# A change to a kernel

A Trainium2 kernel in raw Bass. Each change is traced through the code before it is run; then its result is given, and at the end why.

## The inputs

From the reference program:

~~~python
D_MODEL = 1024
BATCH = 1
SEQ = 1024
DEPTH = 1
DEC_BATCH = 1
DEC_SEQ = 512
PAST_LEN = 128
PLE_DIM = 256
ATTN_WIDTH = D_MODEL // 2
LRU_WIDTH = D_MODEL - ATTN_WIDTH
N_HEADS = 8
HEAD_V = ATTN_WIDTH // N_HEADS
HEAD_QK = HEAD_V // 2
ATTN_SCALE = HEAD_QK ** -0.5
Q_BLOCK = 128
N_BUCKETS = 32
MAX_DIST = 128
LRU_BLOCKS = 8
LRU_BW = LRU_WIDTH // LRU_BLOCKS
LRU_C = 8.0
CONV_W = 4
CONV_LEFT = 2
IN_COLS = 4 * ATTN_WIDTH + 2 * LRU_WIDTH
EPS = 1e-6
kernel_name = "hybrid_diffattn_rglru_encoder"
_drawn_inputs = setup_inputs
def setup_inputs(seed: int = 0) -> dict:
    key = jax.random.key(seed)
    ks = jax.random.split(key, 32)
    f32 = jnp.float32
    nrm = lambda k, s, sc: jax.random.normal(k, s, f32) * sc
    a0 = jax.random.uniform(ks[20], (DEPTH, 2, LRU_WIDTH), f32, 0.9, 0.999)
    s0 = a0 ** (1.0 / LRU_C)
    lru_lambda = jnp.log(s0) - jnp.log1p(-s0)
    return {
        "x_prompt": nrm(ks[0], (BATCH, SEQ, D_MODEL), 1.0),
        "x_sample": nrm(ks[1], (DEC_BATCH, DEC_SEQ, D_MODEL), 1.0),
        "p_prompt": nrm(ks[2], (DEPTH, BATCH, SEQ, PLE_DIM), 1.0),
        "p_sample": nrm(ks[3], (DEPTH, DEC_BATCH, DEC_SEQ, PLE_DIM), 1.0),
        "g_norm": 1.0 + nrm(ks[4], (DEPTH, D_MODEL), 0.02),
        "w_in": nrm(ks[5], (DEPTH, D_MODEL, IN_COLS), D_MODEL ** -0.5),
        "q_norm": 1.0 + nrm(ks[6], (DEPTH, HEAD_QK), 0.02),
        "k_norm": 1.0 + nrm(ks[7], (DEPTH, HEAD_QK), 0.02),
        "lam_q1": nrm(ks[8], (DEPTH, HEAD_QK), 0.1),
        "lam_k1": nrm(ks[9], (DEPTH, HEAD_QK), 0.1),
        "lam_q2": nrm(ks[10], (DEPTH, HEAD_QK), 0.1),
        "lam_k2": nrm(ks[11], (DEPTH, HEAD_QK), 0.1),
        "sub_norm": 1.0 + nrm(ks[12], (DEPTH, HEAD_V), 0.02),
        "rel_bias": nrm(ks[13], (N_BUCKETS, N_HEADS), 0.5),
        "conv_w": nrm(ks[14], (DEPTH, CONV_W, LRU_WIDTH), CONV_W ** -0.5),
        "conv_b": nrm(ks[15], (DEPTH, LRU_WIDTH), 0.01),
        "w_a": nrm(ks[16], (DEPTH, 2, LRU_BLOCKS, LRU_BW, LRU_BW), LRU_BW ** -0.5),
        "b_a": nrm(ks[17], (DEPTH, 2, LRU_WIDTH), 0.1),
        "w_x": nrm(ks[18], (DEPTH, 2, LRU_BLOCKS, LRU_BW, LRU_BW), LRU_BW ** -0.5),
        "b_x": nrm(ks[19], (DEPTH, 2, LRU_WIDTH), 0.1),
        "lru_lambda": lru_lambda,
        "w_out": nrm(ks[21], (DEPTH, ATTN_WIDTH + LRU_WIDTH, D_MODEL), (ATTN_WIDTH + LRU_WIDTH) ** -0.5),
        "w_ple": nrm(ks[22], (DEPTH, PLE_DIM, D_MODEL), PLE_DIM ** -0.5),
        "w_pg": nrm(ks[23], (DEPTH, D_MODEL, D_MODEL), D_MODEL ** -0.5),
        "g_ple": 1.0 + nrm(ks[24], (DEPTH, D_MODEL), 0.02),
    }
def setup_inputs(seed=0):
    import zlib
    import numpy as np
    out = dict(_drawn_inputs(seed))
    spreads = {}
    factors = {'g_norm': 4.446,
     'q_norm': 8.0,
     'k_norm': 8.0,
     'lam_q1': 5.955,
     'lam_k1': 8.0,
     'lam_q2': 2.747,
     'lam_k2': 4.581,
     'sub_norm': 31.708,
     'b_a': 7.87,
     'b_x': 6.099,
     'g_ple': 34.016,
     'conv_b': 5.393}
    for name, (base, spread) in spreads.items():
        noise = np.random.default_rng([zlib.crc32(name.encode()), seed]).standard_normal(out[name].shape)
        drawn = base * np.exp(spread * noise) if base else spread * noise
        out[name] = __import__('jax').numpy.asarray(drawn.astype(out[name].dtype))
    for name, factor in factors.items():
        out[name] = (out[name] * factor).astype(out[name].dtype)
    return out
~~~

## The kernel

This version passes the check below. Parts that the changes do not touch are left out, as marked.

~~~python
from contextlib import ExitStack
import numpy as np
import concourse.bass as bass
from concourse import mybir
F32 = mybir.dt.float32
F32R = mybir.dt.float32r
ALU = mybir.AluOpType
ACT = mybir.ActivationFunctionType
AX = mybir.AxisListType
ds = bass.ds
P = 128
D = 1024
KC = D // P
LONG, SHORT = 1024, 512
# ... lines 15 to 17 left out
HEADS, HV, HQ = 8, 64, 32
A = HEADS * HV
W = D - A
LC = W // P
# ... lines 22 to 24 left out
ATTN_SCALE = HQ ** -0.5
LAM_INIT = 0.8 - 0.6 * 1.0
LRU_C = 8.0
# ... lines 28 to 43 left out
def encoder_layer(nc, x, p_in, g_norm, w_in, norms, lams, rel_bias, onehot, chan, w_a, w_x,
                  w_out, w_ple, w_pg, g_ple, out):
    ctx = ExitStack()
    def sem(name):
        return ctx.enter_context(nc.semaphore(name))
# ... lines 49 to 56 left out
    with ctx:
        def sb(name, shape, dt=F32, at=ctx):
            return at.enter_context(nc.sbuf_tensor(name, shape, dt))
        def psum(name, shape, dt=F32, at=ctx):
            return at.enter_context(nc.psum_tensor(name, shape, dt))
        ident = sb("ident", [P, P])
        neghalf = sb("neghalf", [P, 16])
        norm_sb = sb("norm_sb", [P, 4])
        gains = sb("gains", [P, 4])
        chan_sb = sb("chan_sb", [P, LC, 11])
        rate = sb("rate", [P, LC, 2])
        nrate = sb("nrate", [P, LC, 2])
        neglam = sb("neglam", [P, 1])
# ... lines 70 to 97 left out
        lam_w = sb("lam_w", [P, 3, 2 * HQ], F32, ph1a)
# ... lines 99 to 105 left out
        Y = sb("Y", [P, YLEN], F32, ph1b)
# ... lines 107 to 113 left out
        ph1b.close()
        phase1.close()
        wo_hi = sb("wo_hi", [P, KC, D], F32R)
        wo_lo = sb("wo_lo", [P, KC, D], F32R)
# ... lines 118 to 124 stand in the diff
        phase2 = ExitStack()
# ... lines 126 to 132 stand in the diff
        long_["K"] = sb("Ks", [P, 2, 2, LONG], F32R, phase2)
        long_["O"] = sb("O_", [P, LONG // P, A], F32, phase2)
        phase2.close()
        wg_hi = sb("wg_hi", [P, KC, D], F32R)
        wg_lo = sb("wg_lo", [P, KC, D], F32R)
        phase2s = ExitStack()
        short = {}
        short["bias"] = sb("biasT_s", [P, 2, bias_width(SHORT)], F32, phase2s)
        short["Q"] = sb("Qs_s", [P, 2, 2, SHORT], F32R, phase2s)
# ... lines 142 to 149 stand in the diff
        WS_HI, WS_LO = {0: wo_hi, 1: wg_hi}, {0: wo_lo, 1: wg_lo}
        phase3 = ExitStack()
        mr = sb("mr", [P, KC, P], F32, phase3)
        h_sb = sb("h_sb", [P, 2, D], F32, phase3)
        o_in = sb("o_in", [P, 2, A], F32, phase3)
        O_sq = sb("O_sq", [P, A], F32, phase3)
        O_n = sb("O_n", [P, A], F32, phase3)
        Gt = sb("Gt", [P, 4, P], F32, phase3)
        sso = sb("sso", [P, HEADS], F32, phase3)
        mso = sb("mso", [P, HEADS], F32, phase3)
        rso = sb("rso", [P, HEADS], F32, phase3)
# ... lines 161 to 183 left out
        s_ps = psum("s_ps", [P, 2, LONG], F32, pp2)
        w_ps = psum("w_ps", [P, LONG // P, P], F32, pp2)
        o_ps = psum("o_ps", [P, 2, 512], F32, pp2)
        pp2.close()
        pp3 = ExitStack()
        h_ps = psum("h_ps", [P, 2, 512], F32, pp3)
        t_ps = psum("t_ps", [P, KC, P], F32, pp3)
        g_ps = psum("g_ps", [P, 2, 512], F32, pp3)
# ... lines 192 to 200 stand in the diff
        wA_in = [sem(f"wA_in{s}") for s in range(3)]
        wAhi_done = sem("wAhi_done"); wAlo_done = sem("wAlo_done")
        z_mm = sem("z_mm"); z_sig = sem("z_sig"); z_evac = sem("z_evac"); z_out = [sem(f"z_out{s}") for s in range(NB)]
        wB_in = [sem(f"wB_in{s}") for s in range(4)]
        wBhi_done = sem("wBhi_done"); wBlo_done = [sem("wBlo_gp"), sem("wBlo_dve")]; wB_used = sem("wB_used")
        qkv_mm = sem("qkv_mm"); q_sq = sem("q_sq"); q_red = sem("q_red"); q_ms = sem("q_ms")
        q_rs = sem("q_rs"); qn_done = sem("qn_done"); qT_done = sem("qT_done")
        qhi_done = sem("qhi_done"); qlo_done = sem("qlo_done")
        qh_out = [sem(f"qh_out{s}") for s in range(2)]
        v_evac = sem("v_evac"); v_out = [sem(f"v_out{s}") for s in range(2)]
        lru_x_in = sem("lru_x_in"); lru_g_in = sem("lru_g_in"); gate_w_in = sem("gate_w_in")
        lru_clear = sem("lru_clear"); gate_w_clear = sem("gate_w_clear")
        conv_step = sem("conv_step"); y_done = sem("y_done"); gate_mm = sem("gate_mm")
        sig_done = sem("sig_done"); a_done = sem("a_done"); th_done = sem("th_done"); asq_done = sem("asq_done")
        m_done = sem("m_done"); sqrt_done = sem("sqrt_done"); iy_done = sem("iy_done")
        b_done = sem("b_done"); scan_done = sem("scan_done"); sum_done = sem("sum_done")
        lru_done = sem("lru_done"); lru_out = sem("lru_out")
        phase_over = sem("phase_over")
        passed = sem("passed")
        def apart(eng):
            eng.sem_inc(passed, 1)
        def all_reach(eng, phase):
            eng.drain().then_inc(phase_over, 1)
            eng.wait_ge(phase_over, 5 * phase)
        AT = []
        for q in range(2):
# ... lines 227 to 232 stand in the diff
        fin = {k: sem(f"f_{k}") for k in (
            "o_in0", "o_in1", "o_sq", "o_red", "o_ms", "o_rs", "o_norm", "o_tr",
            "g_in", "mixed", "m_in", "m_hi", "m_lo", "p_in", "p_tr", "p_hi", "p_lo", "x_in0", "x_in1", "gp_in",
# ... lines 236 to 241 left out
        def gate_chunk(c, e, last):
            return LASTM + e if last else 3 * c + 2 + e
        def z_row(m):
            return m + 1 if isinstance(m, int) and m >= LASTM else m
        def line_bank(b):
            return (qT_ps[0:HEADS, b, :, :].rearrange("p a b -> p (a b)") if b < 2 else
                    (uT_ps, b_ps)[b - 2][0:HEADS, 2, :])
        UNITS = {0: (LONG, 0), 1: (SHORT, LONG)}
        @block.sync
        def _(sp):
# ... lines 252 to 371 left out
            def load_bias(q, i, hh):
                n_tok, _ = UNITS[q]
# ... lines 374 to 376 left out
            def load_stack(q, i, hh):
                n_tok, first = UNITS[q]
                for part in range(2):
                    for tile, which, at in ((BUF[q]["Q"], 0, 2 * part), (BUF[q]["Q"], 0, 2 * part + 1),
                                            (BUF[q]["K"], 1, part), (BUF[q]["K"], 1, 2 + part)):
                        sp.dma_start(tile[HQ * at:HQ * at + HQ, hh, :, :].bitcast(F32),
# ... lines 383 to 385 left out
                                     ).then_inc(AT[q][f"stack_in{hh}"], 16)
            for t in range(NT):
                if t == 3:
# ... lines 389 to 391 left out
                    for hh in range(2):
                        load_stack(0, 0, hh)
# ... lines 394 to 397 left out
            for b in range(NB):
                sp.wait_ge(z_out[b], 16 * 12 + 16)
            sp.wait_ge(line_out, 16)
# ... lines 401 to 407 stand in the diff
            for q in range(2):
                n_tok, first = UNITS[q]
                nq = n_tok // P
                a = AT[q]
                B = BUF[q]
                if q:
                    sp.wait_ge(AT[0]["s_mm"], 4 * (LONG // P) + 2 * HEADS * (LONG // P))
                    sp.wait_ge(AT[0]["sb_done"], 4 * (LONG // P) + 2 * HEADS * (LONG // P))
# ... lines 416 to 418 left out
                sp.dma_start(B["V"][:], v_tok[first:first + n_tok, :].rearrange("(t p) c -> p t c", p=P)
# ... lines 420 to 506 left out
        def _(gp):
# ... lines 508 to 559 left out
            for q in range(2):
                n_tok, first = UNITS[q]
                nq = n_tok // P
                a = AT[q]
                B = BUF[q]
                gp.sem_inc(a["w_gp"], 2)
                half = n_tok // 2
                def combine(n, s, r):
                    gp.wait_ge(a["rr_done"], n + 1)
                    gp.wait_ge(a["wT_done"], n + 1)
                    apart(gp)
                    gp.tensor_tensor(B["W"][:, s, half:n_tok], B["E"][:, r, 1, half:n_tok],
                                     ratio[:, s:s + 1].to_broadcast([P, n_tok - half]), ALU.mult).then_inc(a["scaled"], 1)
                    gp.wait_ge(a["scaled"], n + 1)
                    gp.tensor_tensor(B["W"][:, s, half:n_tok], B["W"][:, s, half:n_tok], B["E"][:, r, 0, half:n_tok],
                                     ALU.add).then_inc(a["w_gp"], 1)
                def heads(i):
                    for l in range(2 * nq):
                        combine(2 * nq * i + l, l % 2, l % 4)
# ... lines 579 to 614 left out
        def _(act):
# ... lines 616 to 622 left out
            def split_u(n, s):
                act.wait_ge(uT_done, 2 + n + 1)
                apart(act)
                act.activation(u_hi[:, :, ds(n * P, P)], uT_slot(s).rearrange("p (k t) -> p k t", t=P),
                               ACT.Copy).then_inc(uhi_done, 1)
            def wA_hi_part(m, s, turn):
                act.wait_ge(wA_in[s], 16 * turn + 16)
                act.wait_ge(z_mm, 3 * m + 3)
                act.activation(wA_hi[:, s, :, :], wA_raw[:, s, :, :], ACT.Copy).then_inc(wAhi_done, 1)
            for n in range(3):
                square_x(n, n, 0)
            with act.Fori(0, NT // 4 - 1) as i:
# ... lines 635 to 641 left out
                    square_x(n + 3, (n + 3) % 4, (n + 3) // 4)
            act.wait_ge(line_ps, 1)
            for b in range(4):
# ... lines 645 to 651 stand in the diff
                act.wait_ge(wB_in[k % 4], 32 * g + 16 * (k // 4) + 16)
                if k < KC - 1:
                    act.wait_ge(wB_used, (KC - 1) * g + k + 1)
                else:
                    act.wait_ge(qkv_mm, 1 + NT * g)
                act.activation(wB_hi[:, k, :], wB_raw[:, k % 4, :], ACT.Copy).then_inc(wBhi_done, 1)
            def sig(c, e, mat, dst):
# ... lines 659 to 665 left out
                bias = chan_sb[:, ds(c, 1), col:col + 1].rearrange("p a b -> p (a b)")
                apart(act)
                act.activation(dst[:, 0:LONG], gate_ps[:, 0:2, :].rearrange("p a b -> p (a b)"), ACT.Sigmoid,
                               bias=bias)
                act.activation(dst[:, YS:YS + SHORT], gate_ps[:, 2, :], ACT.Sigmoid, bias=bias).then_inc(sig_done, 1)
# ... lines 671 to 675 left out
            def decays(c, e):
# ... lines 677 to 679 left out
                act.activation(A_[:], R_[:], ACT.Exp,
                               scale=nrate[:, ds(c, 1), e:e + 1].rearrange("p a b -> p (a b)")
# ... lines 682 to 685 left out
                act.activation(TH[:], R_[:], ACT.Tanh,
                               scale=rate[:, ds(c, 1), e:e + 1].rearrange("p a b -> p (a b)")
# ... lines 688 to 728 left out
            with act.Fori(0, 2) as g:
                for t in range(NT + 2):
# ... lines 731 to 739 left out
                    if t >= 2:
# ... lines 741 to 744 left out
                        apart(act)
                        act.activation(qh[:, t % 2, :, :], qT_ps[:, t % 2, :, :], ACT.Copy,
                                       scale=gain).then_inc(qhi_done, 1)
            for t in range(NT):
# ... lines 749 to 752 left out
                act.activation(sq_junk[:, t % 2, :], b_ps[:, t % 3, :], ACT.Copy).then_inc(v_evac, 1)
            all_reach(act, 1)
            for q in range(2):
                n_tok, first = UNITS[q]
                nq = n_tok // P
                a = AT[q]
# ... lines 759 to 803 stand in the diff
            def mix_high(n):
                act.wait_ge(fin["m_in"], 16 * n + 16)
                act.wait_ge(fin["mixed"], 1 + n + 1)
                if not isinstance(n, int) or n > 0:
                    act.wait_ge(fin["h_mm"], n)
                act.activation(m_hi[:], mr[:], ACT.Copy).then_inc(fin["m_hi"], 1)
            mix_high(0)
            for j in range(4):
                act.wait_ge(ws_in[j % 2], 16 * (16 + j // 2) + 16)
                act.activation(wp_hi[:, j // 2, (j % 2) * 512:(j % 2) * 512 + 512], wraw[:, j % 2, :], ACT.Copy
                               ).then_inc(ws_hi_done, 1)
            mix_high(1)
            def tail(n, s):
                act.wait_ge(fin["h_tr"], n + 1)
                act.activation(h_hi[:], t_ps[:], ACT.Copy).then_inc(fin["h_hi"], 1)
# ... lines 819 to 834 left out
        def _(dve):
# ... lines 836 to 852 left out
            def normalise(n, s):
                dve.wait_ge(x_rs, n + 1)
                dve.wait_ge(uT_done, n + 1)
                dve.scalar_tensor_tensor(out=u_tok[:, s % 2, :], in0=x_sb[:, s, :], scalar=rsx[:, s:s + 1], in1=gnB[:],
                                         op0=ALU.mult, op1=ALU.mult).then_inc(u_done, 1)
            def u_low(n, s):
                dve.wait_ge(uhi_done, n + 1)
                dve.tensor_tensor(u_lo[:, :, ds(n * P, P)], uT_slot(s).rearrange("p (k t) -> p k t", t=P),
                                  u_hi[:, :, ds(n * P, P)].bitcast(F32), ALU.subtract).then_inc(ulo_done, 1)
            normalise(0, 0)
            with dve.Fori(0, NT // 4 - 1) as i:
                for l in range(4):
                    normalise(4 * i + l + 1, (l + 1) % 4)
                    u_low(4 * i + l, l % 2)
            for n in range(NT - 4, NT):
                if n + 1 < NT:
# ... lines 869 to 877 stand in the diff
                              ).then_inc(lam_dot, 1)
# ... lines 879 to 885 stand in the diff
            link(dve.tensor_tensor(spv[0], spv[1], spv[3], ALU.mult))
            link(dve.tensor_tensor(spv[1], spv[0], spv[0], ALU.mult))
            link(dve.tensor_scalar(spv[2], spv[1], 1.0 / 17, 1.0 / 15, ALU.mult, ALU.add))
            for odd in (13, 11, 9, 7, 5, 3, 1):
                link(dve.tensor_tensor(spv[3], spv[2], spv[1], ALU.mult))
                link(dve.tensor_scalar(spv[2], spv[3], 1.0 / odd, None, ALU.add))
# ... lines 892 to 902 stand in the diff
            for a, b in ((0, 2), (2 + LONG, 5 + LONG), (XPAD - 1, XPAD)):
                dve.memset(XP[:, a:b], 0.0)
            dve.memset(R_[:, GAP0:GAP1], 0.0)
            dve.memset(G_[:, GAP0:GAP1], 0.0)
            dve.memset(I_[:, GAP0:GAP1], 0.0).then_inc(lru_clear, 1)
            def z_copy(m, b):
                dve.wait_ge(z_mm, 9 + 3 * m + b + 1)
                dve.wait_ge(z_out[b], 16 * m + 16)
                apart(dve)
# ... lines 912 to 914 left out
            def conv_taps(c, taps_of):
                taps = chan_sb[:, ds(c, 1), :].rearrange("p a b -> p (a b)")
# ... lines 917 to 989 left out
            with dve.Fori(0, 2) as g:
                for t in range(NT + 2):
# ... lines 992 to 999 left out
                    if 1 <= t <= NT:
# ... lines 1001 to 1003 left out
                        dve.tensor_tensor(qn[:, o, :].rearrange("p (a b) -> p a b", b=HQ),
                                          b_ps[:, (t - 1) % 3, :].rearrange("p (a b) -> p a b", b=HQ),
                                          rsq[:, o, :].unsqueeze(2).to_broadcast([P, 16, HQ]),
                                          ALU.mult).then_inc(qn_done, 1)
                    if t >= 2:
# ... lines 1009 to 1011 left out
                        dve.scalar_tensor_tensor(out=ql[:, s, :, :].rearrange("p a b -> p (a b)"),
                                                 in0=qT_ps[:, s, :, :].rearrange("p a b -> p (a b)"), scalar=gain,
                                                 in1=qh[:, s, :, :].rearrange("p a b -> p (a b)").bitcast(F32),
                                                 op0=ALU.mult, op1=ALU.subtract).then_inc(qlo_done, 1)
# ... lines 1016 to 1019 left out
            dve.sem_inc(ws_lo_done, 2)
            for q in range(2):
                n_tok, first = UNITS[q]
                nq = n_tok // P
                a = AT[q]
                dve.sem_inc(a["sb_done"], 4 * nq)
# ... lines 1026 to 1092 stand in the diff
            dve.sem_inc(fin["h_lo"], 1)
            dve.sem_inc(fin["e_done"], 1)
            def o_normalise(n, s, i):
                dve.wait_ge(fin[f"o_in{s}"], 16 * i + 16)
                dve.tensor_tensor(O_sq[:], o_in[:, s, :], o_in[:, s, :], ALU.mult).then_inc(fin["o_sq"], 1)
                dve.wait_ge(fin["o_sq"], n + 1)
                dve.tensor_reduce(sso[:], O_sq[:].rearrange("p (a b) -> p a b", b=HV), AX.X, ALU.add
                                  ).then_inc(fin["o_red"], 1)
                dve.wait_ge(fin["o_rs"], n + 1)
                if not isinstance(n, int) or n > 0:
                    dve.wait_ge(fin["o_tr"], n)
                dve.tensor_tensor(O_n[:].rearrange("p (a b) -> p a b", b=HV),
                                  o_in[:, s, :].rearrange("p (a b) -> p a b", b=HV),
                                  rso[:].unsqueeze(2).to_broadcast([P, HEADS, HV]), ALU.mult
                                  ).then_inc(fin["o_norm"], 1)
            def o_gate(n):
                dve.wait_ge(fin["o_tr"], n + 1)
# ... lines 1110 to 1156 left out
        def _(pe):
# ... lines 1158 to 1164 left out
            def product(dst, pairs, before=None):
                n = len(pairs)
                for k, (sh, sl, mh, ml) in enumerate(pairs):
# ... lines 1168 to 1171 left out
                    mm = pe.matmul(dst, sl, mh, start=False, stop=k == n - 1)
                return mm
            def transpose_u(n, s):
                pe.wait_ge(u_done, 4 + n + 1)
                pe.wait_ge(ulo_done, n + 1)
                for k in range(KC):
                    mm = pe.transpose(uT_slot(s)[:, k * P:(k + 1) * P], u_tok[:, s, k * P:(k + 1) * P], ident[:])
# ... lines 1179 to 1183 left out
            for b in range(4):
                mm = pe.matmul(line_bank(b), rb_sb[:], oh_sb[:, b * 512:(b + 1) * 512], start=True, stop=True)
# ... lines 1186 to 1200 left out
            def gate(c, e, mat):
# ... lines 1202 to 1206 left out
                for b, at in enumerate((0, 512, YS)):
                    mm = pe.matmul(gate_ps[:, b, :], gate_w[:, 2 * e + mat, :], Y[:, at:at + 512],
# ... lines 1209 to 1227 left out
            def qkv_tile(g, t, ring):
# ... lines 1229 to 1234 left out
                for k in range(KC):
# ... lines 1236 to 1239 left out
                    mm = pe.matmul(dst, u_lo[:, k, c], wB_hi[:, k, :], start=False, stop=k == n - 1)
# ... lines 1241 to 1244 left out
            with pe.Fori(0, 2) as g:
                for t in range(NT + 2):
                    if t < NT:
                        qkv_tile(g, t, lambda: pe.wait_ge(qn_done, 12 * g + t + 1))
                    if t >= 2:
# ... lines 1250 to 1252 left out
                        for c in range(4):
                            mm = pe.transpose(qT_ps[:, t % 2, c, :], qn[:, t % 2, c * P:(c + 1) * P], ident[:])
                        mm.then_inc(qT_done, 1)
# ... lines 1256 to 1259 left out
            for q in range(2):
                n_tok, first = UNITS[q]
                nq = n_tok // P
                a = AT[q]
# ... lines 1264 to 1316 stand in the diff
                    mm = pe.transpose(t_ps[:, c, :], O_n[:, c * P:(c + 1) * P], ident[:])
                mm.then_inc(fin["o_tr"], 1)
            def mix_product(n):
                pe.wait_ge(fin["m_lo"], 1 + n + 1)
                pe.wait_ge(fin["h_done"], 1 + n)
                for b in range(2):
                    c = slice(b * 512, (b + 1) * 512)
                    mm = product(h_ps[:, b, :], [(m_hi[:, k, :], m_lo[:, k, :], wo_hi[:, k, c], wo_lo[:, k, c])
                                                 for k in range(KC)])
                mm.then_inc(fin["h_mm"], 1)
            def tail(n, s):
                known = isinstance(n, int)
# ... lines 1329 to 1332 left out
                for k in range(KC):
                    mm = pe.transpose(t_ps[:, k, :], h_sb[:, s, k * P:(k + 1) * P], ident[:])
# ... lines 1335 to 1342 left out
                for k in range(PC):
                    mm = pe.transpose(e_ps[:, 0, k * P:(k + 1) * P], p_sb[:, k * P:(k + 1) * P], ident[:])
                mm.then_inc(fin["p_tr"], 1)
                def gate_product():
                    pe.wait_ge(fin["h_lo"], 1 + n + 1)
                    pe.wait_ge(fin["sig"], n + 1)
                    for b in range(2):
                        c = slice(b * 512, (b + 1) * 512)
                        mm = product(g_ps[:, b, :], [(h_hi[:, k, :], h_lo[:, k, :], wg_hi[:, k, c], wg_lo[:, k, c])
                                                     for k in range(KC)])
                    mm.then_inc(fin["g_mm"], 1)
                def embedding_product():
                    pe.wait_ge(ws_lo_done, 2 + 36)
                    pe.wait_ge(fin["p_lo"], n + 1)
                    for b in range(2):
                        c = slice(b * 512, (b + 1) * 512)
                        mm = product(e_ps[:, b, :], [(p_hi[:, k, :], p_lo[:, k, :], wp_hi[:, k, c], wp_lo[:, k, c])
# ... lines 1360 to 1379 left out
def kernel(**inputs):
# ... lines 1381 to 1392 left out
    arrays_in = {
# ... lines 1394 to 1403 left out
        "w_x": g["w_x"][0],
        "w_out": g["w_out"][0],
        "w_ple": g["w_ple"][0],
        "w_pg": g["w_pg"][0],
        "g_ple": g["g_ple"][0],
    }
    nc = bacc.Bacc("TRN2", target_bir_lowering=False, num_devices=1)
    feed, args = {}, []
    for name, a in arrays_in.items():
        a = np.ascontiguousarray(a)
        feed["in_" + name] = a
        args.append(nc.dram_tensor("in_" + name, a.shape, mybir.dt.from_np(a.dtype), kind="ExternalInput").ap())
    out = nc.dram_tensor("out_y", (T, D), F32, kind="ExternalOutput").ap()
    encoder_layer(nc, *args, out)
    y = run(nc, [feed], core_ids=[0]).results[0]["out_y"]
    return y[None, :LONG], y[None, LONG:]
~~~

## The check

Each version is built for the chip and then run in the instruction-level simulator with its race detector on. The run must end, and the outputs must be finite and agree with the reference within bounds. A version can fail by a data race, a semaphore race, a deadlock, NaN or inf, wrong values, a read of memory that it has not written, or a refusal by the build. The simulator fills memory that was never written with NaN and refuses most reads of bytes that still belong to an earlier tile. The race detector takes semaphore waits and drains, with what follows from them, as order. Queue order serves between TensorE's matmuls and transposes, except in the row-tile case below; on another engine it does not order a compute instruction's write after an earlier compute instruction's read, whatever the distance. It also counts as data races, when nothing orders them, two engines on one PSUM bank and 32-partition quadrant, reads included; two matmuls from different row tiles of one tiling mode into one bank and quadrant; and two Pool instructions in which different Q7 cores both read or both write the same 16 partitions, the cores being counted from each operand's start partition. A wait on an engine's compute instruction covers its earlier compute instructions. Most reads of SBUF or PSUM bytes last written under another tensor's name are refused, padding included.

## Change 1, to the kernel above

~~~diff
--- before.py
+++ after.py
@@ -118,7 +118,8 @@
         wraw = sb("wraw", [P, 2, 512])
         nmax = sb("nmax", [P, 4, 2])
         sums = sb("sums", [P, 4, 2])
-        rsum = sb("rsum", [P, 4, 2])
+        rsum = sb("rsum", [P, 16, 2])
+        oT_sb = sb("oT_sb", [P, 512])
         ratio = sb("ratio", [P, 2])
         def bias_width(n):
             return n - 1 + n - P + 1
@@ -126,7 +127,7 @@
         long_ = {}
         long_["E"] = sb("E_", [P, 4, 2, LONG], F32, phase2)
         long_["V"] = sb("V", [P, LONG // P, A], F32, phase2)
-        long_["WT"] = sb("WT", [P, 2, LONG // P, P], F32, phase2)
+        long_["WT"] = sb("WT", [P, 4, LONG // P, P], F32, phase2)
         long_["W"] = sb("Wd", [P, 2, LONG], F32, phase2)
         long_["bias"] = sb("biasT", [P, 2, bias_width(LONG)], F32, phase2)
         long_["Q"] = sb("Qs", [P, 2, 2, LONG], F32R, phase2)
@@ -142,8 +143,8 @@
         short["K"] = sb("Ks_s", [P, 2, 2, SHORT], F32R, phase2s)
         short["V"] = sb("V_s", [P, SHORT // P, A], F32, phase2s)
         short["E"] = sb("E_s", [P, 4, 2, SHORT], F32, phase2s)
-        short["O"] = sb("O_s", [P, LONG // P, A], F32, phase2s)[:, 0:SHORT // P, :]
-        short["WT"] = sb("WT_s", [P, 2, SHORT // P, P], F32, phase2s)
+        short["O"] = sb("O_s", [P, SHORT // P, A], F32, phase2s)
+        short["WT"] = sb("WT_s", [P, 4, SHORT // P, P], F32, phase2s)
         short["W"] = sb("Wd_s", [P, 2, SHORT], F32, phase2s)
         phase2s.close()
         BUF = {0: long_, 1: short}
@@ -192,9 +193,9 @@
         e_ps = psum("e_ps", [P, 2, 512], F32, pp3)
         pp3.close()
         const_in = sem("const_in"); gnB_in = sem("gnB_in"); oh_in = sem("oh_in")
-        ident_done = sem("ident_done"); const_done = sem("const_done"); chain = sem("chain")
+        ident_done = sem("ident_done"); chain = sem("chain")
         line_ps = sem("line_ps"); line_sb = sem("line_sb"); line_out = sem("line_out")
-        lam_exp = sem("lam_exp"); lam_dot = sem("lam_dot"); sp_exp = sem("sp_exp"); sp_abs = sem("sp_abs")
+        lam_exp = sem("lam_exp"); lam_dot = sem("lam_dot"); sp_exp = sem("sp_exp");
         x_in = [sem(f"x_in{s}") for s in range(4)]
         x_sq = sem("x_sq"); x_ms = sem("x_ms"); x_rs = sem("x_rs"); u_done = sem("u_done")
         uT_done = sem("uT_done"); uhi_done = sem("uhi_done"); ulo_done = sem("ulo_done")
@@ -227,6 +228,7 @@
             AT.append({k: sem(f"{k}_{q}") for k in (
                 "stack_in0", "stack_in1", "v_in", "bias_in0", "bias_in1", "s_mm", "sb_done", "e_done", "r_done",
                 "rr_done", "scaled", "w_gp", "w_dve", "wT_done", "wt_done", "o_mm", "o_done")})
+        oT_done = sem("oT_done"); o_tr = sem("o_tr")
         o_stored = sem("o_stored")
         ws_in = [sem(f"ws_in{s}") for s in range(2)]
         ws_hi_done = sem("ws_hi_done"); ws_lo_done = sem("ws_lo_done")
@@ -401,7 +403,7 @@
             all_reach(sp, 1)
             def store_o(q, i):
                 n_tok, first = UNITS[q]
-                sp.wait_ge(AT[q]["o_done"], 2 + 2 * (n_tok // P) * (i + 1))
+                sp.wait_ge(AT[q]["o_done"], 2 * (i + 1))
                 apart(sp)
                 sp.dma_start(o_tok[first:first + n_tok, ds(2 * HV * i, 2 * HV)].rearrange("(t p) c -> p t c", p=P),
                              BUF[q]["O"][:, 0:n_tok // P, ds(2 * HV * i, 2 * HV)]).then_inc(o_stored, 16)
@@ -645,7 +647,7 @@
                 act.activation(line_st[:, b * 512:(b + 1) * 512], line_bank(b), ACT.Copy).then_inc(line_sb, 1)
             act.wait_ge(lam_dot, 1)
             act.activation(lam_w[:, 2, 0:2], lam_w[:, 1, 0:2], ACT.Exp).then_inc(lam_exp, 1)
-            act.wait_ge(sp_abs, 1)
+            act.wait_ge(lam_dot, 2)
             act.activation(sp_w[:, 1, :], sp_w[:, 0, :], ACT.Exp, scale=-1.0).then_inc(sp_exp, 1)
             wA_hi_part(1, 1, 0)
             def wB_hi_part(g, k):
@@ -759,45 +761,42 @@
                 act.sem_inc(a["e_done"], 2)
                 B = BUF[q]
                 act.sem_inc(a["wt_done"], 1)
-                act.sem_inc(a["o_done"], 2)
+                steps = HEADS * nq
                 def exps(n, r, c):
                     act.wait_ge(a["sb_done"], 4 * nq + 2 * n + c + 1)
                     act.activation(B["E"][:, r, c, 0:n_tok], B["E"][:, r, c, 0:n_tok], ACT.Exp, bias=nmax[:, r, c:c + 1],
                                    scale=-1.0, accum_out=sums[:, r, c:c + 1]).then_inc(a["e_done"], 1)
-                def weights_out(n, s):
+                def weights_out(n):
                     act.wait_ge(a["wT_done"], 2 + n + 1)
-                    act.wait_ge(a["o_mm"], n + 1)
-                    act.activation(B["WT"][:, s, 0:nq, :], w_ps[:, 0:nq, :], ACT.Copy).then_inc(a["wt_done"], 1)
-                def o_out(n, s, qt, head):
-                    act.wait_ge(a["o_mm"], 2 + n + 1)
-                    apart(act)
-                    act.activation(B["O"][:, qt, ds(head * HV, HV)], o_ps[:, s, 0:HV], ACT.Copy,
-                                   scale=rsum[:, qt % 4, 0:1]).then_inc(a["o_done"], 1)
-                def heads(i, last):
-                    for l in range(2 * nq):
-                        n = 2 * nq * i + l
-                        if not (last and l + 3 >= 2 * nq):
-                            exps(n + 3, (l + 3) % 4, 0)
-                            exps(n + 3, (l + 3) % 4, 1)
-                        if not (last and l + 1 >= 2 * nq):
-                            weights_out(n + 1, (l + 1) % 2)
-                        for b in ([l - 1] if l else []) + ([l] if l == 2 * nq - 1 else []):
-                            o_out(2 * nq * i + b, b % 2, b % nq, 2 * i + b // nq)
-                        if l % (nq // 2) == 1:
-                            j = l // (nq // 2)
-                            act.wait_ge(ws_in[j % 2], 16 * (8 * q + 2 * i + j // 2) + 16)
-                            apart(act)
-                            act.activation(WS_HI[q][:, ds(2 * i + j // 2, 1), (j % 2) * 512:(j % 2) * 512 + 512],
-                                           wraw[:, j % 2:j % 2 + 1, :], ACT.Copy).then_inc(ws_hi_done, 1)
+                    if n >= 4:
+                        act.wait_ge(a["o_mm"], (n - 4) // 2 + 1)
+                    act.activation(B["WT"][:, n % 4, 0:nq, :], w_ps[:, 0:nq, :], ACT.Copy).then_inc(a["wt_done"], 1)
+                def heads_out(head):
+                    act.wait_ge(a["o_mm"], (head + 1) * nq // 2)
+                    if q or head:
+                        act.wait_ge(o_tr, HEADS * q + head)
+                    act.activation(oT_sb[:, 0:nq * HV], o_ps[:, 0, 0:nq * HV], ACT.Copy).then_inc(oT_done, 1)
+                def split_weights(l, i):
+                    j = l // (nq // 2)
+                    act.wait_ge(ws_in[j % 2], 16 * (8 * q + 2 * i + j // 2) + 16)
+                    act.activation(WS_HI[q][:, 2 * i + j // 2, (j % 2) * 512:(j % 2) * 512 + 512],
+                                   wraw[:, j % 2, :], ACT.Copy).then_inc(ws_hi_done, 1)
                 for n in range(3):
                     for c in range(2):
                         exps(n, n, c)
-                weights_out(0, 0)
-                if q:
-                    act.wait_ge(o_stored, 16 * (HEADS // 2))
-                with act.Fori(0, HEADS // 2 - 1) as i:
-                    heads(i, False)
-                heads(HEADS // 2 - 1, True)
+                weights_out(0)
+                for n in range(steps):
+                    i, l = n // (2 * nq), n % (2 * nq)
+                    if n + 3 < steps:
+                        exps(n + 3, (n + 3) % 4, 0)
+                        exps(n + 3, (n + 3) % 4, 1)
+                    if n + 1 < steps:
+                        weights_out(n + 1)
+                    if n % nq == 0 and n > 0:
+                        heads_out(n // nq - 1)
+                    if l % (nq // 2) == 1:
+                        split_weights(l, i)
+                heads_out(HEADS - 1)
             all_reach(act, 2)
             act.sem_inc(fin["sig"], 1)
             act.sem_inc(fin["esq"], 1)
@@ -869,9 +868,9 @@
                     normalise(n + 1, (n + 1) % 4)
                 u_low(n, n % 2)
             dve.wait_ge(const_in, 48)
-            dve.tensor_scalar(gains[:, 0:1], norm_sb[:, 0:1], ATTN_SCALE, None, ALU.mult).then_inc(const_done, 1)
-            dve.tensor_copy(gains[:, 1:2], norm_sb[:, 1:2]).then_inc(const_done, 1)
-            dve.tensor_scalar(gains[:, 2:3], norm_sb[:, 2:3], 1.0 - LAM_INIT, None, ALU.mult).then_inc(const_done, 1)
+            dve.tensor_scalar(gains[:, 0:1], norm_sb[:, 0:1], ATTN_SCALE, None, ALU.mult)
+            dve.tensor_copy(gains[:, 1:2], norm_sb[:, 1:2])
+            dve.tensor_scalar(gains[:, 2:3], norm_sb[:, 2:3], 1.0 - LAM_INIT, None, ALU.mult)
             link(dve.tensor_tensor(lam_w[:, 0, :].rearrange("p (a b) -> p a b", a=2), lam_sb[:, 0:4:2, :],
                                    lam_sb[:, 1:4:2, :], ALU.mult))
             dve.tensor_reduce(lam_w[:, 1, 0:2], lam_w[:, 0, :].rearrange("p (a b) -> p a b", a=2), AX.X, ALU.add
@@ -879,7 +878,7 @@
             lv = chan_sb[:, :, 9:11]
             spv = [sp_w[:, j, :].rearrange("p (a b) -> p a b", b=2) for j in range(4)]
             link(dve.tensor_scalar(spv[1], lv, -1.0, None, ALU.mult))
-            dve.tensor_tensor(spv[0], spv[1], lv, ALU.max).then_inc(sp_abs, 1)
+            dve.tensor_tensor(spv[0], spv[1], lv, ALU.max).then_inc(lam_dot, 1)
             dve.wait_ge(sp_exp, 1)
             link(dve.tensor_scalar(spv[2], spv[1], 2.0, None, ALU.add))
             link(dve.reciprocal(spv[3], spv[2]))
@@ -892,11 +891,11 @@
             link(dve.tensor_tensor(spv[3], spv[2], spv[0], ALU.mult))
             link(dve.tensor_scalar(spv[1], lv, -1.0, 0.0, ALU.mult, ALU.max))
             link(dve.scalar_tensor_tensor(out=spv[2], in0=spv[3], scalar=2.0, in1=spv[1], op0=ALU.mult, op1=ALU.add))
-            dve.tensor_scalar(rate[:], spv[2], LRU_C, None, ALU.mult).then_inc(const_done, 1)
-            dve.tensor_scalar(nrate[:], spv[2], -LRU_C, None, ALU.mult).then_inc(const_done, 1)
+            dve.tensor_scalar(rate[:], spv[2], LRU_C, None, ALU.mult)
+            dve.tensor_scalar(nrate[:], spv[2], -LRU_C, None, ALU.mult)
             dve.wait_ge(lam_exp, 1)
             link(dve.tensor_tensor(lam_w[:, 1, 0:1], lam_w[:, 2, 1:2], lam_w[:, 2, 0:1], ALU.subtract))
-            dve.tensor_scalar(neglam[:], lam_w[:, 1, 0:1], LAM_INIT, None, ALU.subtract).then_inc(const_done, 1)
+            dve.tensor_scalar(neglam[:], lam_w[:, 1, 0:1], LAM_INIT, None, ALU.subtract)
             dve.wait_ge(uT_done, 2 + NT)
             dve.wait_ge(x_sq, NT)
             dve.wait_ge(line_out, 16)
@@ -1026,67 +1025,71 @@
                 B = BUF[q]
                 dve.sem_inc(a["w_dve"], 2)
                 half = n_tok // 2
-                def biased(n, qt, hh, i, c):
+                steps = HEADS * nq
+                def biased(n, c):
+                    head, qt = n // nq, n % nq
                     if qt == 0 and c == 0:
-                        dve.wait_ge(a[f"bias_in{hh}"], 16 * i + 16)
+                        dve.wait_ge(a[f"bias_in{head % 2}"], 16 * (head // 2) + 16)
                     dve.wait_ge(a["s_mm"], 4 * nq + 2 * n + c + 1)
-                    if c == 0 and (not isinstance(n, int) or n >= 4):
+                    if c == 0 and n >= 4:
                         dve.wait_ge(a["w_dve"], n - 1)
                         dve.wait_ge(a["w_gp"], n - 1)
-                    b = B["bias"][:, hh, P * qt:P * qt + n_tok]
-                    apart(dve)
-                    dve.tensor_tensor_reduce(B["E"][:, qt % 4, c, 0:n_tok], s_ps[:, c, 0:n_tok], b[:, ::-1], -1.0, 3e38,
-                                             ALU.add, ALU.min, nmax[:, qt % 4, c:c + 1]).then_inc(a["sb_done"], 1)
-                def reciprocals(n, r):
+                    b = B["bias"][:, head % 2, P * qt:P * qt + n_tok]
+                    dve.tensor_tensor_reduce(B["E"][:, n % 4, c, 0:n_tok], s_ps[:, c, 0:n_tok], b[:, ::-1], -1.0, 3e38,
+                                             ALU.add, ALU.min, nmax[:, n % 4, c:c + 1]).then_inc(a["sb_done"], 1)
+                def reciprocals(n):
                     dve.wait_ge(a["e_done"], 2 + 2 * n + 2)
-                    if not isinstance(n, int) or n >= 4:
-                        dve.wait_ge(a["o_done"], n - 1)
-                    dve.reciprocal(rsum[:, r, :], sums[:, r, :]).then_inc(a["r_done"], 1)
-                def factor(n, r):
+                    dve.reciprocal(rsum[:, n % 16, :], sums[:, n % 4, :]).then_inc(a["r_done"], 1)
+                def factor(n):
                     dve.wait_ge(a["r_done"], n + 1)
                     dve.wait_ge(a["w_gp"], n + 1)
-                    dve.scalar_tensor_tensor(out=ratio[:, r % 2:r % 2 + 1], in0=sums[:, r, 0:1],
-                                             scalar=rsum[:, r, 1:2], in1=neglam[:], op0=ALU.mult, op1=ALU.mult
+                    dve.scalar_tensor_tensor(out=ratio[:, n % 2:n % 2 + 1], in0=sums[:, n % 4, 0:1],
+                                             scalar=rsum[:, n % 16, 1:2], in1=neglam[:], op0=ALU.mult, op1=ALU.mult
                                              ).then_inc(a["rr_done"], 1)
-                def combine(n, r):
+                def combine(n):
                     dve.wait_ge(a["rr_done"], n + 1)
                     dve.wait_ge(a["wT_done"], n + 1)
+                    r = n % 4
                     dve.scalar_tensor_tensor(out=B["W"][:, r % 2, 0:half], in0=B["E"][:, r, 1, 0:half],
                                              scalar=ratio[:, r % 2:r % 2 + 1], in1=B["E"][:, r, 0, 0:half],
                                              op0=ALU.mult, op1=ALU.add).then_inc(a["w_dve"], 1)
-                def heads(i, last):
-                    for l in range(2 * nq):
-                        n = 2 * nq * i + l
-                        ahead = not (last and l + 4 >= 2 * nq)
-                        due = not (last and l + 2 >= 2 * nq)
-                        hh = (l + 4) // nq
-                        if due:
-                            reciprocals(n + 2, (l + 2) % 4)
-                            factor(n + 2, (l + 2) % 4)
-                            combine(n + 2, (l + 2) % 4)
-                        if ahead:
-                            biased(n + 4, (l + 4) % nq, hh % 2, i + hh // 2, 0)
-                            biased(n + 4, (l + 4) % nq, hh % 2, i + hh // 2, 1)
-                        if l % (nq // 2) == nq // 2 - 1:
-                            j = l // (nq // 2)
-                            k, c = 2 * i + j // 2, slice((j % 2) * 512, (j % 2) * 512 + 512)
-                            dve.wait_ge(ws_hi_done, 16 * q + 4 * i + j + 1)
-                            apart(dve)
-                            dve.tensor_tensor(WS_LO[q][:, ds(k, 1), c], wraw[:, j % 2:j % 2 + 1, :],
-                                              WS_HI[q][:, ds(k, 1), c].bitcast(F32), ALU.subtract
-                                              ).then_inc(ws_lo_done, 1)
+                def heads_scaled(head):
+                    if q and head == 0:
+                        dve.wait_ge(o_stored, 16 * (HEADS // 2))
+                    dve.wait_ge(o_tr, HEADS * q + head + 1)
+                    dve.wait_ge(a["r_done"], (head + 1) * nq)
+                    at = head * nq % 16
+                    dve.tensor_tensor(B["O"][:, 0:nq, head * HV:(head + 1) * HV],
+                                      o_ps[:, 1, 0:nq * HV].rearrange("p (t d) -> p t d", d=HV),
+                                      rsum[:, at:at + nq, 0:1].to_broadcast([P, nq, HV]), ALU.mult
+                                      ).then_inc(a["o_done"], 1)
+                def split_weights(l, i):
+                    j = l // (nq // 2)
+                    k, c = 2 * i + j // 2, slice((j % 2) * 512, (j % 2) * 512 + 512)
+                    dve.wait_ge(ws_hi_done, 16 * q + 4 * i + j + 1)
+                    dve.tensor_tensor(WS_LO[q][:, k, c], wraw[:, j % 2, :], WS_HI[q][:, k, c].bitcast(F32),
+                                      ALU.subtract).then_inc(ws_lo_done, 1)
                 for n in range(4):
                     for c in range(2):
-                        biased(n, n, 0, 0, c)
-                    if n == 1 and q:
-                        dve.wait_ge(AT[0]["o_done"], 2 + HEADS * (LONG // P))
+                        biased(n, c)
                     if 1 <= n <= 2:
-                        reciprocals(n - 1, n - 1)
-                        factor(n - 1, n - 1)
-                        combine(n - 1, n - 1)
-                with dve.Fori(0, HEADS // 2 - 1) as i:
-                    heads(i, False)
-                heads(HEADS // 2 - 1, True)
+                        reciprocals(n - 1)
+                        factor(n - 1)
+                        combine(n - 1)
+                for n in range(steps):
+                    i, l = n // (2 * nq), n % (2 * nq)
+                    if n + 2 < steps:
+                        reciprocals(n + 2)
+                        factor(n + 2)
+                        combine(n + 2)
+                    if n + 4 < steps:
+                        biased(n + 4, 0)
+                        biased(n + 4, 1)
+                    if n % nq == 2 and n > nq:
+                        heads_scaled(n // nq - 1)
+                    if l % (nq // 2) == nq // 2 - 1:
+                        split_weights(l, i)
+                heads_scaled(HEADS - 1)
             dve.sem_inc(fin["o_norm"], 2)
             dve.sem_inc(fin["mixed"], 1)
             dve.sem_inc(fin["h_done"], 1)
@@ -1264,53 +1267,64 @@
                 B = BUF[q]
                 pe.sem_inc(a["s_mm"], 4 * nq)
                 pe.sem_inc(a["wT_done"], 2)
-                pe.sem_inc(a["o_mm"], 2)
-                def scores(n, qt, hh, i, c):
+                steps = HEADS * nq
+                def scores(n, c):
+                    head, qt = n // nq, n % nq
+                    hh = head % 2
                     if qt == 0 and c == 0:
-                        pe.wait_ge(a[f"stack_in{hh}"], 128 * i + 128)
+                        pe.wait_ge(a[f"stack_in{hh}"], 128 * (head // 2) + 128)
                     pe.wait_ge(a["sb_done"], 4 * nq - 2 + 2 * n + c + 1)
                     for b in range(n_tok // 512):
                         mm = pe.matmul(s_ps[:, c, b * 512:(b + 1) * 512], B["Q"][:, hh, c, qt * P:(qt + 1) * P],
                                        B["K"][:, hh, c, b * 512:(b + 1) * 512], start=True, stop=True)
                     mm.then_inc(a["s_mm"], 1)
-                def turn(n, s):
+                def turn(n):
                     pe.wait_ge(a["w_dve"], 2 + n + 1)
                     pe.wait_ge(a["w_gp"], 2 + n + 1)
                     pe.wait_ge(a["wt_done"], n + 1)
                     for k in range(nq):
-                        mm = pe.transpose(w_ps[:, k, :], B["W"][:, s, k * P:(k + 1) * P], ident[:])
+                        mm = pe.transpose(w_ps[:, k, :], B["W"][:, n % 2, k * P:(k + 1) * P], ident[:])
                     mm.then_inc(a["wT_done"], 1)
-                def values(n, s, head):
+                def values(n):
+                    head, pair = n // nq, n % nq // 2
                     pe.wait_ge(a["wt_done"], 1 + n + 1)
-                    pe.wait_ge(a["o_done"], n + 1)
+                    if pair == 0 and (q or head):
+                        pe.wait_ge(oT_done, HEADS * q + head)
                     for k in range(nq):
-                        mm = pe.matmul(o_ps[:, s, 0:HV], B["WT"][:, s, k, :], B["V"][:, k, ds(head * HV, HV)],
-                                       start=k == 0, stop=k == nq - 1)
+                        for j in range(2):
+                            mm = pe.matmul(o_ps[HV * j:HV * j + HV, 0, pair * P:(pair + 1) * P],
+                                           B["V"][:, k, head * HV:(head + 1) * HV], B["WT"][:, (n - 1 + j) % 4, k, :],
+                                           start=k == 0, stop=k == nq - 1)
                     mm.then_inc(a["o_mm"], 1)
-                def heads(i, last):
-                    for l in range(2 * nq):
-                        n = 2 * nq * i + l
-                        ahead = not (last and l + 4 >= 2 * nq)
-                        hh = (l + 4) // nq
-                        if not (last and l + 1 >= 2 * nq):
-                            turn(n + 1, (l + 1) % 2)
-                        if ahead:
-                            scores(n + 4, (l + 4) % nq, hh % 2, i + hh // 2, 0)
-                            scores(n + 4, (l + 4) % nq, hh % 2, i + hh // 2, 1)
-                        values(n, l % 2, 2 * i + l // nq)
+                def heads_back(head):
+                    pe.wait_ge(oT_done, HEADS * q + head + 1)
+                    if head:
+                        pe.wait_ge(a["o_done"], head)
+                    for pair in range(nq // 2):
+                        mm = pe.transpose(o_ps[:, 1, pair * P:(pair + 1) * P], oT_sb[:, pair * P:(pair + 1) * P],
+                                          ident[:])
+                    mm.then_inc(o_tr, 1)
                 if q:
                     pe.wait_ge(AT[0]["sb_done"], 4 * (LONG // P) + 2 * HEADS * (LONG // P))
                 for n in range(4):
                     for c in range(2):
-                        scores(n, n, 0, 0, c)
+                        scores(n, c)
                 if q:
                     pe.wait_ge(AT[0]["wt_done"], 1 + HEADS * (LONG // P))
-                    pe.wait_ge(AT[0]["o_done"], 2 + HEADS * (LONG // P))
+                    pe.wait_ge(AT[0]["o_done"], HEADS)
                 pe.wait_ge(a["v_in"], 16)
-                turn(0, 0)
-                with pe.Fori(0, HEADS // 2 - 1) as i:
-                    heads(i, False)
-                heads(HEADS // 2 - 1, True)
+                turn(0)
+                for n in range(steps):
+                    if n + 1 < steps:
+                        turn(n + 1)
+                    if n + 4 < steps:
+                        scores(n + 4, 0)
+                        scores(n + 4, 1)
+                    if n % nq == 1 and n > nq:
+                        heads_back(n // nq - 1)
+                    if n % 2:
+                        values(n)
+                heads_back(HEADS - 1)
             def turn_o(n):
                 pe.wait_ge(fin["o_norm"], 2 + n + 1)
                 for c in range(LC):
~~~

### Trace

1. Hunks in order.
 - `rsum` grows to `[P, 16, 2]` and `oT_sb [P, 512]` is new.
 - Long `WT` goes from 2 to 4 slots (8 to 16 KiB).
 - `O_s` shrinks from 16 to 8 KiB, and `WT_s` grows from 4 to 8 KiB.
 - `const_done` and `sp_abs` go; `oT_done` and `o_tr` are new.
 - `store_o` waits for `2 * (i + 1)`.
 - ACT waits `lam_dot` 2; its attention loop is unrolled, with `heads_out` replacing `o_out`, and its `o_stored` wait goes.
 - DVE drops the `const_done` increments, counts `lam_dot` twice, unrolls, and gains `heads_scaled`, which holds the moved `o_stored` wait.
 - PE unrolls; `values` writes transposed outputs to `o_ps` bank 0, and `heads_back` writes bank 1.

2. `lam_dot`. The `tensor_reduce` makes it 1 and the `ALU.max` instruction makes it 2, both on DVE. ACT waits for 1, then 2. Neither level has a second maker, and DVE does not overwrite `spv[1]` before `sp_exp`. Closed. No removed line waits on `const_done`; the readers of `gains`, `rate` and `neglam` come much later.

3. `values`. For n = 1, `pair` = 0; j = 0 reads WT slot 0 and writes partitions 0–63, and j = 1 reads slot 1 and writes 64–127. `lhsT` is V `[128, 64]` and `rhs` is `[128, 128]`, so the output is 64 × 128. Could the interleaved starts clear each other? The Trainium skill's PSUM page limits a clear to the bank and the quadrants written; these are quadrants 0–1 and 2–3, so they are independent. Both matmuls use all 128 rows, so no two row tiles meet. Later pairs in the bank start only after earlier groups have finished accumulating. Closed.

4. WT slots. `weights_out(n)` waits `o_mm >= (n - 4) // 2 + 1`. At n = 4 and n = 5 that is 1, made by `values(1)`, which reads slots 0 and 1. At n = 63 it is 30, made by `values(59)`. Closed.

5. Output chain, q = 0, nq = 8. `heads_out(0)` at ACT n = 8 waits `o_mm` 4, made by `values(7)`. PE at n = 9 runs `heads_back(0)` after `oT_done` 1, and `values(9)` waits `oT_done` 1 before refilling bank 0. DVE at n = 10 waits `o_tr` 1 and reads bank 1; `heads_back(1)` waits `o_done` 1. `heads_out(1)` waits `o_tr` 1 before rewriting `oT_sb`. Column `pair*128 + j*64 + d` equals `t*64 + d`, matching the rearrange. The last head's three calls run ACT, PE, DVE, with no cycle. For q = 1, head 0 the values wait `oT_done` 8 and `AT[0]["o_done"]` 8. Closed.

6. `rsum` on DVE, a write after a read. `heads_scaled(0)` reads slots 0–7 at iteration 10; `reciprocals(16)` rewrites slot 0 at iteration 14. That waits `e_done` for `exps(16)`, which waits `sb_done` for `biased(16)`, issued at iteration 12 after the read. A wait covers the engine's earlier instructions, so the chain orders it. With nq = 4, the read is at 4·head + 6, `biased` at 4·head + 12 and the rewrite at 4·head + 14. Closed. `store_o(q, i)` at `2 * (i + 1)` covers heads 2i and 2i + 1.

7. Placement. The long set and the run of `wg_hi`, `wg_lo` and the short set are opened from the same place, since `phase2.close()` is followed by `wg_hi`, `wg_lo` and the short set. Sizes in KiB per partition, from the start of phase 2, assuming freed stack space is reused in order:
 - Long now: E 0–32, V 32–48, WT 48–64, W 64–72, bias 72–87 (2·1920·4 = 15360 bytes), Q 87–103, K 103–119, O 119–135.
 - `wg_hi` 0–32, `wg_lo` 32–64.
 - Short now: bias 64–71 (2·896·4 = 7168 bytes), Q 71–79, K 79–87, V 87–95, E 95–111, O 111–119, WT 119–127, W 127–131.
 Before: long W 56–64, bias 64–79, Q 79–95, K 95–111, O 111–127; short O 111–127, WT 127–131, W 131–135. The peak was 135 and still is; the growth below it is 96 + 2048 bytes. The rest of the total is left out, so no space verdict is formed.

8. Does the overlay still match the waits? Before, `O_s` lay exactly on long `O`, while `WT_s` and `W_s` lay beyond it. Now `WT_s` lies on long O rows t = 0..3 and `W_s` on t = 4..5. Long O is still read by `store_o(0, 3)`, a DMA issued after `o_done` 8, with completion in `o_stored`.

9. Writers of `W_s` in q = 1. DVE `combine(0)` waits `rr_done` 1 and `wT_done` 1 (already met by `pe.sem_inc(a["wT_done"], 2)`). The Pool `combine` waits the same two. `rr_done` comes from DVE after `heads_scaled(7)` of q = 0, so O's writes are ordered, but nothing there waits for the store DMA's read. The only remaining wait in the printed lines is `dve.wait_ge(o_stored, 16 * (HEADS // 2))` in `heads_scaled` with q = 1, head 0, at DVE iteration 6. `combine(0)` is issued in the prologue, well before it.

10. Writers of `WT_s` in q = 1. ACT `weights_out(0)` waits `wT_done` 3, and for n < 4 no `o_mm`. The old `act.wait_ge(o_stored, ...)` is gone. PE `turn(0)` waits `AT[0]["o_done"]` 8, which says O was written, not that its store finished. So ACT may overwrite O rows 0–3 while `store_o(0, 3)` reads them. Nothing orders the two: a data race.

11. The other overlays. Short `bias` now lies on long `W`. Sync's printed waits before the q = 1 loads are all of `s_mm` and all of `sb_done`. The last `biased(63)` is at DVE iteration 59; `combine(62)` and `combine(63)` come at 60 and 61, and `turn(62)`, `turn(63)` read `W` later. With only those waits the bias DMA overwrites a live `W`. The lines of the load itself are left out, so a further wait there cannot be excluded; step 10 needs none of them. Short Q's first KiB also covers the end of `W`. `E_s` and `O_s` lie on long Q and K, whose readers `s_mm` covers; `V_s` lies on Q. `wg_lo` lies on V and WT: ACT writes it in q = 1 at l = 1, after `wT_done` of `turn(2)`, issued behind all q = 0 PE reads, so that closes.

12. Weighing. The first fault in time is the bias load over `W` at the end of q = 0, on the printed waits; next come `W_s` and `WT_s` over O while its last store may be in flight, resting on printed lines. Both are unordered accesses whatever the timing. A changed byte owner or wrong values could also follow, but the race detector's report is the expected first failure. The arithmetic and semaphore counts of the new output path hold; the moved addresses do not.

Verdict before the run: it fails with a data race (chance of passing: 5 in 100).

### Result

The version failed with a data race.

~~~text
RaceCondition: Single-core race (core 0)
WRITE(Qs_s) without proper synchronization with prior op READ(Wd) which is PE instruction #3231, but this WRITE is only synchronized with PE instructions through #3208. The current op is SDMA packets on HWDGE queue of SP (qSPDynamicHW) engines 0,1,2,3,4,5,6,7,8,9,10,11,12,13,14,15 (#300 on engine 0).
Prior Instruction I-8640 :  PE Matmult out=[dt.float32@w_ps_set+768:[[1024, 128], [1, 128]]] in=[dt.float32@ident_set:[[128, 128], [1, 128]], dt.float32@Wd_set+1792:[[2048, 128], [1, 128]]] start_tensor_calc=True stop_tensor_calc=True is_transpose=True tile_size=(128, 128) tile_position=(0, 0) 
Current Instruction I-909 :  SP DMACopy out=[dt.float32@Qs_s_set:[[2048, 32], [512, 2], [1, 512]]] in=[dt.float32@qk_t_set+1024:[[1536, 32], [49152, 2], [1, 512]]] queue=qSPDynamicHW mode=Copy oob_is_err=True cce_op=AluOpType.bypass single_packet=False ant_dge_precooked=True  update:S[stack_in0_1]+=16
~~~

## Trying a fix

Step 11 found this: the `Qs_s` load (I-909, `stack_in0_1`) meets `Wd` reads to PE #3231, synchronized only through #3208. Long `W` must leave the DMA-loaded range; moving it last does that and clears `W_s`. `WT_s` over O, step 10, needs the `o_stored` wait.

~~~diff
--- before.py
+++ after.py
@@ -129,9 +129,9 @@
         long_["V"] = sb("V", [P, LONG // P, A], F32, phase2)
         long_["WT"] = sb("WT", [P, 4, LONG // P, P], F32, phase2)
-        long_["W"] = sb("Wd", [P, 2, LONG], F32, phase2)
         long_["bias"] = sb("biasT", [P, 2, bias_width(LONG)], F32, phase2)
         long_["Q"] = sb("Qs", [P, 2, 2, LONG], F32R, phase2)
         long_["K"] = sb("Ks", [P, 2, 2, LONG], F32R, phase2)
         long_["O"] = sb("O_", [P, LONG // P, A], F32, phase2)
+        long_["W"] = sb("Wd", [P, 2, LONG], F32, phase2)
         phase2.close()
         wg_hi = sb("wg_hi", [P, KC, D], F32R)
@@ -785,4 +785,6 @@
                     for c in range(2):
                         exps(n, n, c)
+                if q:
+                    act.wait_ge(o_stored, 16 * (HEADS // 2))
                 weights_out(0)
                 for n in range(steps):
~~~

Long bias, Q and K return to 64–111 KiB, bias and Q under the short loads, where the `s_mm` and `sb_done` waits cover them, and K under `E_s`. `W_s` meets only long `W`, whose last reads precede the new scores on PE. `WT_s` waits for the stores. The peak stays 135 KiB. The main risks are a left-out sync line that makes the earlier `o_stored` wait a deadlock, and a fault hidden in the second unit's output path; both seem small. Chance of passing: 85 in 100.

The patched version passed the check.

The run confirms the cure in the simulator; the patched version was not run on a chip. The moved `long_["W"]` removes the reported overlap. PE #3231 is only the read that the message names: `turn(62)` and `turn(63)` read `Wd` later. No run tested the `o_stored` wait alone, so its need is unproven. It gives up an overlap: `weights_out(0)` of q = 1 now waits for all four q = 0 stores.

## Why change 1 failed

The rule is that a write needs an order after the last read of its bytes, whichever tensor names them. The message and the check supply it. Before the change `Qs_s` lay on `biasT`, whose last reader `sb_done` covers. The grown `WT` moves `Wd` up so that `Qs_s` covers its last KiB, and the loads' order on PE ends at the last scores, before `turn(61)`. A chip can be harmed, since the DMA page of the Trainium skill gives only a semaphore as a DMA's ordering, so `turn(61)` could read Q data.

The trace in hindsight. Steps 7 and 11 decided it: "Short Q's first KiB also covers the end of `W`" is the reported pair, and the layout sums recount correctly.

Step 12 is false in "The first fault in time is the bias load over `W`": the reported write is `Qs_s`, and the bias load's own lines are left out.

Step 11 is false in "step 10 needs none of them". PE's `turn(0)` also waits for `v_in`, and `scores` for `stack_in0`, both raised by sync, some of whose lines before the q = 1 V load are left out; a wait there could order the store first. For the same reason "Nothing orders the two" in step 10 and "resting on printed lines" in step 12 claim more than the print shows; step 9's chain also passes through `scores` and `stack_in0`.

Step 11 is also false in "ACT writes it in q = 1 at l = 1": `wg_lo` is `WS_LO[1]`, which DVE writes, while ACT writes `wg_hi`. DVE's write waits for `ws_hi_done`, which ACT raises after `weights_out(2)` has waited for `turn(2)`, so that overlay still closes.

Whether the `W_s` and `WT_s` races of steps 9 and 10 were real stays unsettled, since no run reported them. The patched version has neither: `W_s` now lies on `Wd`, and `WT_s` still lies on `O_`, on rows 4 to 7, but ACT first waits for `o_stored`.

To carry over. When a buffer grows in a region whose addresses a later buffer set reuses, recompute both layouts in bytes and check, for each new overlap, that the waits before each new writer's first write cover the old buffer's last reads and writes on every engine and DMA, here transposes issued after the last score matmul.
